# A change to a kernel

A Trainium2 kernel in raw Bass. Each change is traced through the code before it is run; then its result is given, and at the end why.

## The inputs

From the reference program:

~~~python
D_MODEL = 1024
BATCH = 1
SEQ = 256
DEPTH = 1
HEAD_DIM = 64
BRANCH_WIDTH = D_MODEL // 2
N_BRANCHES = 4
N_HEADS = BRANCH_WIDTH // HEAD_DIM
SSM_HEADS = N_HEADS
SSM_GROUPS = 2
SSM_STATE = 128
SSM_CONV = 4
SSM_CHUNK = 256
SSM_BC = SSM_GROUPS * SSM_STATE
SSM_CONV_DIM = BRANCH_WIDTH + 2 * SSM_BC
MOBA_BLOCK = 256
MOBA_TOPK = 3
MOBA_Q_CHUNK = 64
FOX_Q_BLOCK = 128
SWA_WINDOW = 128
SWA_KV_HEADS = 2
REL_BUCKETS = 32
REL_MAX_EXACT = REL_BUCKETS // 2
REL_MAX_DISTANCE = 1024
N_BIAS_HEADS = 2 * N_HEADS
D_FF = 256 * math.ceil(8 * D_MODEL / 3 / 256)
NORM_EPS = 1e-6
SPLIT_SIZES = (
    BRANCH_WIDTH,
    SSM_CONV_DIM,
    SSM_HEADS,
    3 * BRANCH_WIDTH,
    3 * BRANCH_WIDTH,
    N_HEADS,
    BRANCH_WIDTH,
    2 * SWA_KV_HEADS * HEAD_DIM,
    N_BRANCHES * D_MODEL,
)
D_IN_PROJ = sum(SPLIT_SIZES)
SPLIT_POINTS = [int(v) for v in np.cumsum(SPLIT_SIZES)[:-1]]
CHUNK = 64
Q_BLOCK = 128
N_MIX_HEADS = D_MODEL // HEAD_DIM
RWKV_DECAY_LORA = 64
def setup_inputs(seed=0):
    out = dict(first_inputs(seed))
    for name, value in second_inputs(seed + 1).items():
        if name != "x":
            out[name + "_2"] = value
    return out
def setup_inputs(seed=0):
    import zlib
    import numpy as np
    out = dict(_drawn_inputs(seed))
    spreads = {}
    factors = {'conv_b': 3.3,
     'sinks': 2.795,
     'rwkv_w2_2': 6.622,
     'rwkv_a0_2': 4.159,
     'rwkv_k_k_2': 118.866,
     'rwkv_k_a_2': 3.15,
     'rwkv_gn_g_2': 15.496,
     'rwkv_gn_b_2': 39.949,
     'mla_q_norm_g_2': 8.0,
     'mla_kv_norm_g_2': 8.0,
     'mla_q_qk_g_2': 8.0,
     'mla_k_qk_g_2': 8.0,
     'gdn_o_norm_g_2': 13.124,
     'ln_ffn_g_2': 3.564,
     'rwkv_r_k_2': 4.069}
    for name, (base, spread) in spreads.items():
        noise = np.random.default_rng([zlib.crc32(name.encode()), seed]).standard_normal(out[name].shape)
        drawn = base * np.exp(spread * noise) if base else spread * noise
        out[name] = jnp.asarray(drawn.astype(out[name].dtype))
    for name, factor in factors.items():
        out[name] = (out[name] * factor).astype(out[name].dtype)
    return out
~~~

## The kernel

This version passes the check below. Parts that the changes do not touch are left out, as marked.

~~~python
from contextlib import ExitStack
import concourse.bass as bass
from concourse import mybir
F32 = mybir.dt.float32
F32R = mybir.dt.float32r
I32 = mybir.dt.int32
ALU = mybir.AluOpType
ACT = mybir.ActivationFunctionType
AX_X = mybir.AxisListType.X
P = 128
S = 256
TT = S // P
D = 1024
KD = D // P
# ... lines 15 to 26 left out
LEVELS = 7
# ... lines 28 to 41 left out
JOBS = [("in1", i, j) for i in range(11) for j in range(2)]
JOBS += [("gate", i, j) for i in range(8) for j in range(2)]
# ... lines 44 to 50 stand in the diff
SPLIT_IN2 = 3
SPLIT = ("in1", "branch", "out1", "ffn1", "down1", "out2", "ffn2", "down2")
PIECE = 2048
PIECES = [(n, i, j) for n, i, w in CHUNKS if n in SPLIT or (n == "in2" and i < SPLIT_IN2)
# ... lines 55 to 57 left out
PIECE_AT = {p: k for k, p in enumerate(PIECES)}
GATE_PIECE = 2 * 512
GATE_PIECES = [(i, j) for i in range(8) for j in range(4)]
# ... lines 61 to 76 left out
P2COL, NP2 = columns(PARAMS2)
# ... lines 78 to 90 left out
    return sum(1 for p in PIECES[:PIECE_AT[kind, index, j] + 1] if p[0] in counted)
def norm_fills(n):
    return [(("norm", n, b), 4 + b) for b in range(4)]
def ring(names, banks, start=0):
    return [(name, banks[(start + k) % len(banks)]) for k, name in enumerate(names)]
HIGH = [4, 5, 6, 7]
ALL8 = [4, 5, 6, 7, 0, 1, 2, 3]
FILLS = norm_fills(0) + [(("table",), 4)]
# ... lines 99 to 106 left out
HALVES = [(0, 1), (2, 3), (4, 5)]
BY_B, BY_K = [[(kind, g) for both in HALVES for g in both] for kind in ("by_b", "by_k")]
# ... lines 109 to 112 left out
BETWEEN = {("rw", 1): [("av", 0), ("av", 1)], ("rw", 2): [("gq_r", 0), ("gq_r", 1)], ("rw", 3): [("gk_r", 0), ("gk_r", 1)],
           ("rw", 4): [("decay", g) for g in range(3)], ("rw", 5): [("beta", 0), ("beta", 1)],
           ("rw", 6): [("g_e",), ("g_k",)] + [("gkk", g) for both in HALVES for g in both],
           ("gd", 1): [("st",), ("gqk", 0), ("gqk", 1)], ("gd", 2): [("sa", 1), ("gqk", 2), ("gqk", 3)],
# ... lines 117 to 122 stand in the diff
        out += [(fam, "p", lv, g) for g in range(3)] + BETWEEN.get((fam, lv), [])
        out += [(fam, "t" if lv < LEVELS - 1 else "tt", lv, g) for g in range(3)] + AFTER.get((fam, lv), [])
# ... lines 125 to 134 stand in the diff
FILL_USES = []
_seen = [0] * 8
for _name, _b in FILLS:
    FILL_USES.append(_seen[_b])
    _seen[_b] += 1
def build(nc, x, weights, params, params2, consts, tables, rel_bias, norm_final, positions, table_dram, out):
    with ExitStack() as ctx:
        def sb(name, shape, dt=F32):
            return ctx.enter_context(nc.sbuf_tensor(name, shape, dt))
        sems = {}
        def sem(name):
            if name not in sems:
                sems[name] = ctx.enter_context(nc.semaphore(name))
            return sems[name]
        places = {}
        def placed(name, shape):
            places[name] = (nc.sbuf_base + 31) // 32 * 32
            return sb(name, shape)
        def over(name, place, at, shape):
            return nc.alloc_sbuf_tensor_at(name, [P] + shape, F32R, offset=places[place] + 4 * at)
        rings = [placed(f"weights{i}", [P, SLOT]) for i in range(NRING)]
        RING_LOW = [over(f"RING_LOW{i}", f"weights{i}", 0, [SLOT]) for i in range(NRING)]
        X = sb("X", [P, TT, D])
        HN = placed("HN", [P, TT, D])
# ... lines 159 to 165 stand in the diff
        STAT = sb("STAT", [P, 64])
        SM8 = placed("SM8", [P, 1792])
        DECAY_PARTS = over("DECAY_PARTS", "SM8", 1280, [512])
        PICK = [placed(f"PICK{i}", [P, NH]) for i in range(2)]
        PICK = [over(f"PICK_PARTS{i}", f"PICK{i}", 0, [NH]) for i in range(2)]
# ... lines 171 to 176 stand in the diff
        IN2_HIGH, IN2_LOW = over("IN2_HIGH", "ARENA", 11008, [KD, S]), over("IN2_LOW", "ARENA", 13056, [KD, S])
        W_HIGH = [[over(f"W_HIGH{b}{i}", "ARENA", at, [PIECE]) for i, at in enumerate(ats)]
# ... lines 179 to 202 left out
        P2 = BIAS[:, :, :].rearrange("p a b -> p (a b)")
# ... lines 204 to 206 left out
        def level_mask(lv, n=4):
# ... lines 208 to 242 left out
        A3, KK, GM, BON, GG, LW, G3, E3, T3 = [area(2816 + 768 * i, 3, S) for i in range(9)]
        GZ = area(9728, 12, S)
        GQ, GK, GV, GGT = [GZ[:, 3 * i:3 * i + 3, :] for i in range(4)]
        GKB = area(12800, 3, S)
        GKE, GQD, GKD = [area(13568 + 384 * i, 3, P) for i in range(3)]
        BTk, KTk, GKT = [HN[:, 0, 384 * i:384 * (i + 1)] if i < 2 else area(14720, 384) for i in range(3)]
        VT = HN[:, 1, 0:768].rearrange("p (c w) -> p c w", c=2)
        GVT = area(15104, 2, 384)
        GSQ = [GKB, area(13568, 3, S)]
        STRICT = {"rw": area(15872, NM, P), "gd": area(8192, NM, P)}
        CORNERS = area(15104, NM, HD)
        YE, YQ = area(15872, 3, S), area(16640, 3, S)
# ... lines 255 to 257 left out
        UM, VD = {"rw": UMR, "gd": UMG}, {"rw": VDR, "gd": VDG}
# ... lines 259 to 272 left out
        SQQ = area(19520, 8, QK)
# ... lines 274 to 280 stand in the diff
            return BK[FILLS[FILL_AT[name]][1]]
        def job_bank(job):
            return BK[JOB_AT[job] % 4]
        def fill_arrived(eng, name):
            eng.wait_ge(sem("fills_written"), FILL_AT[name] + 1)
            return bank_of(name)
        def fill_out(ins, name):
            ins.then_inc(sem(f"fill_out{FILLS[FILL_AT[name]][1]}"), 1)
        def wait_fill_out(eng, name):
            f = FILL_AT[name]
            eng.wait_ge(sem(f"fill_out{FILLS[f][1]}"), FILL_USES[f] + 1)
        def job_arrived(eng, job):
            eng.wait_ge(sem("jobs_written"), JOB_AT[job] + 1)
            return job_bank(job)
        def job_out(ins, job):
            ins.then_inc(sem(f"job_out{JOB_AT[job] % 4}"), 1)
        def wait_job_out(eng, job):
            j = JOB_AT[job]
            eng.wait_ge(sem(f"job_out{j % 4}"), j // 4 + 1)
        def piece_parts(k):
            kind, i, _ = PIECES[k]
# ... lines 302 to 325 left out
        def wait_piece_used(eng, k):
# ... lines 327 to 329 left out
            elif kind in ("ffn1", "ffn2", "in1", "in2"):
                eng.wait_ge(sem("jobs_written"), JOB_AT[kind, i, j] + 1)
            elif kind == "branch":
                eng.wait_ge(sem("jobs_written"), JOB_AT[kind, i, 2 * j + 1] + 1)
            elif kind in ("out1", "out2"):
                eng.wait_ge(sem("jobs_written"), JOB_AT[kind, i, 1] + 1)
            elif PIECES[k + 1:k + 2] and PIECES[k + 1][0] == kind:
                eng.wait_ge(sem(kind + "_pieces_read"), pieces_before(kind, i, j, (kind,)))
            else:
                eng.wait_ge(sem("fills_written"), FILL_AT[kind, 3] + 1)
# ... lines 340 to 345 left out
        def wait_gate_piece_used(eng, p):
            i, j = GATE_PIECES[p]
            if j == 3:
                eng.wait_ge(sem("jobs_written"), JOB_AT["gate", i, 1] + 1)
# ... lines 350 to 363 left out
        def _(sp):
# ... lines 365 to 371 stand in the diff
                if k == 0:
                    sp.wait_ge(sem("x0_in"), 16)
                if k == 1:
                    sp.wait_ge(sem("consts_in"), 16 * 3)
                src = weights[OFFSET[k]:OFFSET[k + 1]].rearrange("(p n) -> p n", p=P)
                if k == 0:
                    to, src = [a.rearrange("p (k n) -> p k n", k=KD) for a in (rings[0][:, 0:width], src)]
                    sp.dma_start(to[:, :, 0:256], src[:, :, 0:256]).then_inc(sem("first_weights_in"), 16)
                    sp.dma_start(to[:, :, 256:384], src[:, :, 256:384]).then_inc(sem("weights_in0"), 16)
                    continue
                if k == 2:
                    sp.dma_start(NF[:, :], norm_final).then_inc(sem("late_in"), 16)
                    sp.dma_start(POS[:, :], positions).then_inc(sem("late_in"), 16)
                sp.dma_start(rings[k % NRING][:, 0:width], src).then_inc(sem(f"weights_in{k % NRING}"), 16)
            for b in range(4):
                wait_fill_out(sp, ("down2", b))
# ... lines 388 to 390 left out
            sp.wait_ge(sem("out_stored"), 16 * 4)
# ... lines 392 to 411 left out
        def _(pe):
            state = {"fill": 0, "job": 0, "operand": None}
            def wait_operand(k):
                if state["operand"] is not None:
                    if k % 2 == 0:
                        wait_fill_out(pe, (*state["operand"], k // 2))
                    if k == KD - 1:
                        state["operand"] = None
            def open_fill(name):
                f = state["fill"]
                assert FILLS[f][0] == name, (FILLS[f], name)
                b = FILLS[f][1]
                if FILL_USES[f]:
                    pe.wait_ge(sem(f"fill_out{b}"), FILL_USES[f])
                return BK[b]
# ... lines 427 to 432 left out
            def close_fill(ins):
                state["fill"] += 1
                ins.then_inc(sem("fills_written"), 1)
            def open_job(job):
                j = state["job"]
                assert JOBS[j] == job, (JOBS[j], job)
                if j >= 4:
                    pe.wait_ge(sem(f"job_out{j % 4}"), j // 4)
                return BK[j % 4]
            def close_job(ins):
                state["job"] += 1
                ins.then_inc(sem("jobs_written"), 1)
            def chunk(kind, i, k, n):
# ... lines 446 to 453 stand in the diff
            def keep_running(n):
                j = state["job"]
                if j >= 4:
                    pe.wait_ge(sem(f"job_out{j % 4}"), j // 4)
                for _ in range(n):
                    pe.matmul(BK[j % 4][:, 0:P], ident, ident, start=True, stop=True)
            def norm_transposes(n, meanwhile):
# ... lines 461 to 464 left out
                for tt in range(TT):
                    keep_running(meanwhile[tt])
                    pe.wait_ge(sem(f"hn{tt}_ready"), n + 1)
                    for b in range(4):
# ... lines 469 to 474 left out
                        if tt == TT - 1:
                            ins.then_inc(sem("fills_written"), 1)
# ... lines 477 to 482 left out
            def product3(o, left, right, first=True, last=True, at=0):
                n = len(left[0])
                for k in range(n):
                    wait_operand(at + k)
                    for a, b in ((0, 0), (0, 1), (1, 0)):
                        ins = pe.matmul(o, left[a][k], right[b][k], start=(first and k == 0 and a + b == 0),
                                        stop=(last and k == n - 1 and a == 1))
                return ins
# ... lines 491 to 501 left out
            def f_job(kind, i, j):
                w = chunk(kind, i, KD, 4 * P)
                o = open_job((kind, i, j))
                for t in range(2):
                    ins = product_f(o[:, t * S:(t + 1) * S], w, (2 * j + t) * P)
                close_job(ins)
# ... lines 508 to 535 left out
            first = (FIRST_HIGH, FIRST_LOW)
# ... lines 537 to 539 left out
            for n, low in enumerate(("first_low_by_pool", "first_low_by_dve")):
                pe.wait_ge(sem(low), 1)
                ks = range(4 * n, 4 * n + 4)
# ... lines 543 to 742 left out
            def down(kind, high, low, nk, ready, fills):
# ... lines 744 to 747 left out
                def part(c, k, b):
                    t, (tt, dc) = 2 * c + k, divmod(b, 2)
                    w = split_piece(kind, c // 2, c % 2)
                    return product3(o[b][:, :], [[part[:, t, tt * P:(tt + 1) * P]] for part in (high, low)],
                                    [[part[:, k, dc * 512:(dc + 1) * 512]] for part in w],
                                    first=(t == 0), last=(t == nk - 1))
# ... lines 754 to 846 left out
            def row_sums(o, src):
                for c in range(2):
                    for t in range(3):
                        ins = pe.matmul(o[32 * c:32 * c + 32, :], HEADS[:, 32 * t:32 * t + 32], src[:, t, c * P:(c + 1) * P],
                                        start=(t == 0), stop=(t == 2))
                return ins
# ... lines 853 to 898 left out
            spread_rows([("kk_r", 0), ("kk_r", 1)], KROWS)
# ... lines 900 to 910 stand in the diff
                o = open_fill(name)
# ... lines 912 to 927 left out
            for spots in head_pairs("by_b"):
# ... lines 929 to 932 left out
                for q in range(2):
                    for o, n, m, c, h in spots:
                        pb, t = place(h)
                        a = c * P + q * HD
                        ins = pe.matmul(o[q * HD:(q + 1) * HD, n * S + P:(n + 1) * S], A3[pb:pb + HD, t, a:a + HD],
# ... lines 938 to 951 stand in the diff
                    pb, t = place(h)
# ... lines 953 to 957 left out
            def removed_values():
                for g in range(6):
                    wait_fill_out(pe, ("by_k", g))
                for c in range(2):
                    wait_fill_out(pe, ("v_T", c))
# ... lines 963 to 1077 left out
            def delta_after(lv):
# ... lines 1079 to 1081 left out
                elif lv == 2:
                    wait_fill_out(pe, ("sa", 1))
# ... lines 1084 to 1107 left out
            def inverse(fam, part, after=None):
                um, vd, turn = UM[fam], VD[fam], 0 if fam == "rw" else 1
                for lv in range(1, LEVELS - 1):
                    for g in range(3):
                        pe.wait_ge(sem("masked_by_pool"), 15 * turn + 3 * (lv - 1) + g + 1)
                        if lv == 1:
                            pe.wait_ge(sem("inverse_started"), 3 * turn + g + 1)
# ... lines 1115 to 1119 left out
                    for g in range(3):
                        wait_fill_out(pe, (fam, "p", lv, g))
                        if lv > 1:
                            pe.wait_ge(sem("turned_by_dve"), 15 * turn + 3 * (lv - 2) + g + 1)
# ... lines 1124 to 1129 stand in the diff
                    for n in range(4):
                        ins = pe.matmul(o[HD:P, n * HD:(n + 1) * HD], STRICT[fam][0:HD, 4 * g + n, HD:P], TMC[0:HD, 4 * g + n, :],
# ... lines 1132 to 1137 stand in the diff
                    o = open_fill((fam, "tt", LEVELS - 1, g))
                    for n in range(4):
# ... lines 1140 to 1150 stand in the diff
                wait_fill_out(pe, ("av", c))
            solve(("sa", 0), "rw", RR, 0)
            inverse("gd", delta_between, delta_after)
            wait_inverse("gd")
            for name in (("gv_T", 0), ("gv_T", 1), ("gk_T",)):
# ... lines 1156 to 1162 stand in the diff
                    if k == 0:
                        assert open_job(("out2", dc, tt)) is o
                        state["job"] += 1
# ... lines 1166 to 1172 stand in the diff
                elif k == 3 and tt == TT - 1:
                    ins.then_inc(sem("first_halves"), 1)
# ... lines 1175 to 1194 left out
            outputs([("o", 0), ("o", 1)], [(SA, GAT)], lambda t: GQD[:, t, :], ST)
# ... lines 1196 to 1201 stand in the diff
            for k in range(4, KD):
# ... lines 1203 to 1215 left out
            def hidden_tile(o, n, w, t, ks):
                return product3(o[:, n * S:(n + 1) * S], [[part[:, k, t * P:(t + 1) * P] for k in ks] for part in w],
                                [[part[:, k, :] for k in ks] for part in (OVER_HT, OVER_HN)],
                                first=(ks[0] == 0), last=(ks[-1] == KD - 1), at=ks[0])
# ... lines 1220 to 1254 left out
        def staged(job):
            if job == ("in2", 6, 0):
                return area(24320, 512)
            return (area(15872, 2, 512) if job[0:2] == ("in2", 4) else STG)[:, STAGED[job] % 2, :]
        @block.scalar
        def _(act):
# ... lines 1261 to 1300 left out
            def scale_second(m):
                act.wait_ge(sem("token_scales"), 2 * TOKEN_NORMS[m] + 2)
                src, scale = (HN, TWO_SCALES[:, 1, 1:2]) if m == 2 else (X, RSTD[:, 1:2])
                act.activation(HN[:, 1, 512:D], src[:, 1, 512:D], ACT.Copy, scale=scale).then_inc(sem("hn1_second"), 1)
            def split_high(k):
                if k >= len(PIECES):
                    return
                kind, i, _ = PIECES[k]
                slot, turn = weight_slots(kind, i)
                act.wait_ge(sem(f"weights_in{slot}"), 16 * turn)
# ... lines 1311 to 1316 left out
                elif PIECES[k] in FIRST_HIDDEN:
                    wait_piece_used(act, PIECE_AT["out2", 1, 0])
                elif PIECES[k] == ("ffn2", 1, 0):
                    act.wait_ge(sem("first_hidden_read"), 1)
                elif PIECES[k] == ("in1", 2, 0):
                    wait_piece_used(act, PIECE_AT["in1", 0, 0])
                elif k >= 2 and kind != "out2" and PIECES[k] != ("in1", 1, 0):
                    wait_piece_used(act, k - 2)
                act.activation(like_source(piece_parts(k)[0], k), piece_source(k), ACT.Copy).then_inc(sem("pieces_high"), 1)
# ... lines 1326 to 1334 left out
            def stage(job, reader):
                o = job_arrived(act, job)
                n = len(stage_readers)
# ... lines 1338 to 1344 stand in the diff
                if p >= len(GATE_PIECES):
                    return
                slot, turn = weight_slots("gate", GATE_PIECES[p][0])
                act.wait_ge(sem(f"weights_in{slot}"), 16 * turn)
                if p >= 2:
                    wait_gate_piece_used(act, p - 2)
                high, _, src = gate_parts(p)
                act.activation(high, src, ACT.Copy).then_inc(sem("gate_high"), 1)
            def conv_tap(n, release=True):
                job, half, _ = conv_tile(n)
# ... lines 1355 to 1362 left out
                    ins = act.activation(ACC[:, n % 2, :], src, ACT.Identity, bias=bias, scale=w[3])
# ... lines 1364 to 1370 stand in the diff
                act.wait_ge(sem("conv_sum"), n + 1)
                act.activation(TH[:, n % 2, :], ACC[:, n % 2, :], ACT.Tanh).then_inc(sem("conv_tanh"), 1)
# ... lines 1373 to 1381 left out
            def take_fill(name, dst, n, scale=1.0, rows=P):
                o = fill_arrived(act, name)
                fill_out(act.activation(dst, o[0:rows, 0:n], ACT.Copy, scale=scale), name)
            def flat(t):
                return t.rearrange("p a b -> p (a b)")
# ... lines 1387 to 1423 left out
            for tt in range(TT):
                o = job_arrived(act, ("in1", 10, tt))
                act.activation(SILZ[:, tt, :], o[:, :], ACT.Tanh, scale=0.5).then_inc(sem("z_tanh"), 1)
# ... lines 1427 to 1602 left out
            act.activation(LO[:, 1, :], LO[:, 1, :], ACT.Tanh, scale=0.5).then_inc(sem("lora_by_act"), 1)
# ... lines 1604 to 1623 left out
            act.activation(BETA, BETA, ACT.Tanh, scale=0.5).then_inc(sem("beta_tanh"), 1)
# ... lines 1625 to 1658 left out
            conv_tap(15)
# ... lines 1660 to 1686 stand in the diff
                    for g in range(3):
                        take_fill((fam, "p", lv, g), flat(PMC[:, 4 * g:4 * g + 4, :]), 256)
# ... lines 1689 to 1691 left out
                for g in range(3):
# ... lines 1693 to 1705 stand in the diff
                        take_fill(("av", c), RR[:, c, :], 384, -1.0)
                elif lv == 5:
# ... lines 1708 to 1712 left out
                    for q in range(2):
                        half = slice(q * HD, (q + 1) * HD)
# ... lines 1715 to 1721 left out
            def delta_between(lv):
# ... lines 1723 to 1729 stand in the diff
                    take_fill(("y", 1), YE[:, 2, :], S)
                elif lv == 3:
                    act.wait_ge(sem("decayed_by_pool"), 4)
                    for c in range(2):
                        take_fill(("gv_T", c), GVT[:, c, :], 384)
                    take_fill(("gk_T",), GKT, 384)
# ... lines 1736 to 1742 stand in the diff
            take_fill(("sa", 0), SA[:, 0, :], 384)
            inverse("gd", delta_between, delta_after)
# ... lines 1745 to 1750 left out
                act.activation(flat(GQ[:, a:b, :]), o[:, 0:(b - a) * S], ACT.Square).then_inc(sem("o_squares"), 1)
# ... lines 1752 to 1758 stand in the diff
            for tt in range(TT):
# ... lines 1760 to 1780 left out
        def _(dve):
# ... lines 1782 to 1788 left out
            def flat(t):
                return t.rearrange("p a b -> p (a b)")
# ... lines 1791 to 1850 left out
            def conv_taps(n):
                job, half, _ = conv_tile(n)
                w, _ = conv_weights(n)
# ... lines 1854 to 1865 left out
            def conv_out(n):
                dve.wait_ge(sem("conv_tanh"), n + 1)
                dve.scalar_tensor_tensor(out=conv_tile(n)[2], in0=TH[:, n % 2, :], scalar=1.0, in1=ACC[:, n % 2, :],
                                         op0=ALU.add, op1=ALU.mult).then_inc(sem("conv_done"), 1)
# ... lines 1870 to 2325 left out
            conv_taps(15)
# ... lines 2327 to 2337 stand in the diff
            dve.transpose(at[:, :, HD:P], at[:, :, 0:HD]).then_inc(sem("masks_turned"), 1)
            fill_arrived(dve, ("v_T", 1))
            for q in range(2):
                half = slice(q * HD, (q + 1) * HD)
# ... lines 2342 to 2346 left out
                link(dve.tensor_tensor(um, at, level_mask(0) if fam == "rw" else um, ALU.mult))
# ... lines 2348 to 2354 left out
            def turn(fam, lv, g):
# ... lines 2356 to 2362 left out
            def inverse(fam, part, after=None):
                for lv in range(1, LEVELS - 1):
# ... lines 2365 to 2367 left out
                    for g in range(3):
                        turn(fam, lv, g)
# ... lines 2370 to 2375 stand in the diff
                    dve.memset(UM[fam][HD:P, 4 * g:4 * g + 4, :], 0.0).then_inc(sem("halves_zeroed"), 1)
            def rwkv_between(lv):
# ... lines 2378 to 2410 left out
                elif lv == 6:
# ... lines 2412 to 2416 left out
                    dve.wait_ge(sem("first_masks_by_pool"), 2)
# ... lines 2418 to 2423 stand in the diff
                    r = rhs[:, 1, :].rearrange("p (t q w) -> p q t w", q=2, w=HD)[:, par]
                    src = o[:, 0:3 * HD].rearrange("p (t w) -> p t w", t=3)
                    fill_out(dve.tensor_tensor(r, r, src, ALU.subtract), (name, par))
            def inner_products(gs):
                dve.wait_ge(sem("decayed_by_pool"), 1)
                for g in gs:
                    m = GAT[:, 2 * g:2 * g + 2, :]
# ... lines 2431 to 2437 stand in the diff
                        ins = dve.tensor_scalar(ST[:, t, :], o[:, t * HD:(t + 1) * HD], GM[:, t, P - 1:P], EGC[:, t:t + 1],
# ... lines 2439 to 2452 left out
                elif lv == 4:
                    wait_fill_out(dve, ("gn_ss",))
                    dve.reciprocal(NROWS, NROWS).then_inc(sem("norm_rows"), 1)
                    for t in range(3):
# ... lines 2457 to 2463 stand in the diff
                    wait_fill_out(dve, ("av", 1))
                    subtract_state("r1", RR)
                elif lv == 4:
                    dve.wait_ge(sem("y2_split"), 1)
                    for name, a, b in ((("gn_r", 0), 0, 2), (("gn_r", 1), 2, 3)):
                        o = fill_arrived(dve, name)
# ... lines 2470 to 2489 stand in the diff
                    ins = dve.tensor_tensor(dst[:, 2 * g:2 * g + 2, :], o[:, :, q, :],
# ... lines 2491 to 2494 left out
            split_low(PIECE_AT["out2", 0, 0])
            o = fill_arrived(dve, ("gst",))
# ... lines 2497 to 2503 stand in the diff
                for n, t in enumerate(tiles):
                    ins = dve.scalar_tensor_tensor(out=GKB[:, t, :], in0=o[:, n * S:(n + 1) * S], scalar=prm2("o_norm"),
# ... lines 2506 to 2509 left out
            wait_fill_out(dve, ("o", 1))
# ... lines 2511 to 2522 stand in the diff
                dve.wait_ge(sem("y2_ready"), 2 + tiles[-1])
                dve.sem_inc(sem(f"fill_out{FILLS[FILL_AT[name]][1]}"), 1)
            last_low(2)
            wait_piece_used(dve, PIECE_AT["out2", 1, 0])
# ... lines 2527 to 2556 left out
        def _(pool):
# ... lines 2558 to 2657 left out
def kernel(**inputs):
# ... lines 2659 to 2676 left out
    r, k, v, zw_za, zg, lat, gd = np.split(w2, np.cumsum([384, 384, 384, 128, 128, 416]), axis=1)
    rw = np.concatenate([zw_za, zg, k, v, r], axis=1)
# ... lines 2679 to 2682 left out
        "gate": lambda i: k_tiles(splits["gate"][:, i * 512:(i + 1) * 512]),
# ... lines 2684 to 2709 left out
    for lv in range(LEVELS):
# ... lines 2711 to 2738 left out
    after = np.where(key >= t, 0.0, NEG)
# ... lines 2740 to 2759 left out
~~~

## The check

Each version is built for the chip and then run in the instruction-level simulator with its race detector on. The run must end, and the outputs must be finite and agree with the reference within bounds. A version can fail by a data race, a semaphore race, a deadlock, NaN or inf, wrong values, a read of memory that it has not written, or a refusal by the build. The simulator fills memory that was never written with NaN and refuses most reads of bytes that still belong to an earlier tile. The race detector takes semaphore waits and drains, with what follows from them, as order. Queue order serves between TensorE's matmuls and transposes, except in the row-tile case below; on another engine it does not order a compute instruction's write after an earlier compute instruction's read, whatever the distance. It also counts as data races, when nothing orders them, two engines on one PSUM bank and 32-partition quadrant, reads included; two matmuls from different row tiles of one tiling mode into one bank and quadrant; and two Pool instructions in which different Q7 cores both read or both write the same 16 partitions, the cores being counted from each operand's start partition. A wait on an engine's compute instruction covers its earlier compute instructions. Most reads of SBUF or PSUM bytes last written under another tensor's name are refused, padding included.

## Change 1, to the kernel above

~~~diff
--- before.py
+++ after.py
@@ -44,7 +44,7 @@
 JOBS += [("branch", i, j) for i in range(4) for j in range(4)]
 JOBS += [("out1", i, j) for i in range(2) for j in range(2)]
 JOBS += [("ffn1", i, j) for i in range(FF1_CHUNKS) for j in range(2)]
-JOBS += [("in2", i, j) for i in range(7) for j in range(3 if i == 3 else 2)]
+JOBS += [("in2", i, j) for i in range(7) for j in range({3: 3, 6: 1}.get(i, 2))]
 JOBS += [("out2", i, j) for i in range(2) for j in range(2)]
 JOBS += [("ffn2", i, j) for i in range(FF2_CHUNKS) for j in range(2)]
 JOB_AT = {j: k for k, j in enumerate(JOBS)}
@@ -117,6 +117,8 @@
            ("gd", 3): [("gn_mean", 0), ("gn_mean", 1), ("gqk", 4), ("gqk", 5)]}
 AFTER = {("gd", 1): [("r1", 0), ("r1", 1)], ("gd", 2): [("y", 0), ("y", 1)],
          ("gd", 3): [("gv_T", 0), ("gv_T", 1), ("gk_T",), ("gn_ss",)], ("gd", 4): [("gn_r", 0), ("gn_r", 1)]}
+GATE_FILL = {"rw": ("gate", 1), "gd": ("gate", 2)}
+GATE_BANK = JOB_AT["in2", 6, 0] % 4
 def inverse_fills(fam):
     out = []
     for lv in range(1, LEVELS):
@@ -125,10 +127,13 @@
     return out
 POST = [("du", 0), ("gst",), ("gr1", 0), ("gr1", 1), ("du", 1), ("o", 0), ("o", 1), ("o_ss",),
         ("o_r", 0), ("o_r", 1)]
-FILLS += [(("kk_r", 0), 5), (("kk_r", 1), 6), (("bonus", 0), 7), (("bonus", 1), 4), (("g_ss",), 5),
+FILLS += [(("kk_r", 0), 5), (("kk_r", 1), 6), (("bonus", 0), 7), (("bonus", 1), 4),
           (("b_T",), 6), (("k_T",), 7), (("v_T", 0), 4), (("v_T", 1), 6)]
-FILLS += list(zip(BY_B, (7, 4, 3, 0, 6, 7))) + [(("yM_T",), 4)]
-FILLS += ring(BY_K + inverse_fills("rw") + [("sa", 0)] + inverse_fills("gd"), [3, 0, 1, 5, 6, 7, 4, 2])
+FILLS += list(zip(BY_B, (7, 4, 3, 0, 6, 7))) + [(("g_ss",), 5), (("gate", 0), GATE_BANK), (("yM_T",), 4)]
+_lists = [BY_K + inverse_fills("rw"), [("sa", 0)] + inverse_fills("gd")]
+_banks = ring(_lists[0] + _lists[1], [3, 0, 5, 6, 7, 4, 2])
+FILLS += _banks[:len(_lists[0])] + [(GATE_FILL["rw"], GATE_BANK)]
+FILLS += _banks[len(_lists[0]):] + [(GATE_FILL["gd"], GATE_BANK)]
 FILLS += ring(POST, HIGH)
 FILLS += norm_fills(3) + [(("down2", b), 4 + b) for b in range(4)]
 FILL_AT = {name: k for k, (name, _) in enumerate(FILLS)}
@@ -159,7 +164,7 @@
         HT = placed("HT", [P, KD, S])
         PRM = sb("PRM", [P, NP1])
         CST = sb("CST", [P, NC])
-        NF = sb("NF", [P, D])
+        NF = placed("NF", [P, D])
         RELB = sb("RELB", [32, 2 * NH])
         POS = sb("POS", [P, TT], I32)
         BIAS = placed("BIAS", [P, 16, S])
@@ -171,6 +176,8 @@
         negident = sb("negident", [P, P])
         one_minus_mu = sb("one_minus_mu", [P, 11])
         ARENA = placed("ARENA", [P, 26112])
+        Y_RW_AT = (P2COL["uq"][0] + 7) // 8 * 8
+        Y_RW_LOW, Y_MLA_LOW = over("Y_RW_LOW", "BIAS", Y_RW_AT, [3, S]), over("Y_MLA_LOW", "NF", 0, [2, S])
         OVER_HT, OVER_HN = over("OVER_HT", "HT", 0, [KD, S]), over("OVER_HN", "HN", 0, [KD, S])
         MIX_LOW = over("MIX_LOW", "ARENA", 17408, [KD, S])
         FIRST_HIGH, FIRST_LOW = over("FIRST_HIGH", "BIAS", 0, [KD, S]), over("FIRST_LOW", "BIAS", KD * S, [KD, S])
@@ -274,7 +281,11 @@
         QTm, KTm = area(20288, MH, S), area(21312, MH, S)
         COS, SIN, ROT = area(22336, TT, 16), area(22368, TT, 16), area(19520, 4, 128)
         YM = NF[:, 0:512].rearrange("p (t w) -> p t w", t=TT)
-        YT2 = HT
+        Y_RW = P2[:, Y_RW_AT:Y_RW_AT + 3 * S].rearrange("p (t w) -> p t w", t=3)
+        Y_MLA = NF[:, 0:512].rearrange("p (t w) -> p t w", t=2)
+        Y_GD = HT[:, 5:8, :]
+        def y2_low(k):
+            return Y_RW_LOW[:, k, :] if k < 3 else Y_MLA_LOW[:, k - 3, :] if k < 5 else OVER_HT[:, k, :]
         HF2 = area(24576, 2, 512)
         BK = [ctx.enter_context(nc.psum_tensor(f"bank{i}", [P, 512], F32)) for i in range(8)]
         def bank_of(name):
@@ -365,7 +376,9 @@
             for k, (kind, i, width) in enumerate(CHUNKS):
                 if k >= NRING:
                     was, n = CHUNKS[k - NRING][0:2]
-                    if (was, n, 0) in PIECE_AT:
+                    if (was, n) == ("in2", 6):
+                        sp.wait_ge(sem("fills_written"), FILL_AT[GATE_FILL["gd"]] + 1)
+                    elif (was, n, 0) in PIECE_AT:
                         sp.wait_ge(sem("pieces_split"), max(PIECE_AT[p] for p in PIECES if p[:2] == (was, n)) + 1)
                     else:
                         sp.wait_ge(sem("jobs_written"), max(JOB_AT[j] for j in JOBS if j[:2] == (was, n)) + 1)
@@ -446,8 +459,8 @@
                 slot, turn = weight_slots(kind, i)
                 pe.wait_ge(sem(f"weights_in{slot}"), 16 * turn)
                 return rings[slot][:, 0:k * n].rearrange("p (k n) -> p k n", k=k)
-            def product_f(o, w, a, n=P):
-                for k in range(KD):
+            def product_f(o, w, a, n=P, ks=range(KD)):
+                for k in ks:
                     wait_operand(k)
                     ins = pe.matmul(o, w[:, k, a:a + n], HT[:, k, :], start=(k == 0), stop=(k == KD - 1))
                 return ins
@@ -900,11 +913,8 @@
             f_job("in2", 5, 1)
             pe.wait_ge(sem("heads_done"), NP + MH)
             head_sums([("bonus", 0), ("bonus", 1)], T3, "rw_squares", 2)
-            f_job("in2", 6, 0)
-            pe.wait_ge(sem("gdn_squares"), 2)
-            o = open_fill(("g_ss",))
-            row_sums(o[:, 0:P], GSQ[0])
-            close_fill(row_sums(o[:, P:2 * P], GSQ[1]))
+            last_chunk = chunk("in2", 6, KD, 512)
+            close_job(product_f(open_job(("in2", 6, 0))[:, 0:S], last_chunk, 0))
             pe.wait_ge(sem("rw_factors"), 1)
             pe.wait_ge(sem("factors_by_pool"), 1)
             for name, src in ((("b_T",), A3), (("k_T",), K3)):
@@ -938,14 +948,18 @@
                                         ARENA[pb:pb + HD, 3584 + t * S + a:3584 + t * S + a + P], start=True, stop=True)
                         if q == 1 and n == 1:
                             close_fill(ins)
-            f_job("in2", 6, 1)
+            pe.wait_ge(sem("gdn_squares"), 2)
+            o = open_fill(("g_ss",))
+            row_sums(o[:, 0:P], GSQ[0])
+            close_fill(row_sums(o[:, P:2 * P], GSQ[1]))
+            wait_job_out(pe, ("in2", 6, 0))
+            close_fill(product_f(open_fill(("gate", 0))[:, 0:S], last_chunk, P))
             o = open_fill(("yM_T",))
             for j in range(2):
                 for tt in range(TT):
                     ins = pe.transpose(o[:, j * S + tt * P:j * S + (tt + 1) * P],
                                        YM[:, tt, j * P:(j + 1) * P], ident)
             close_fill(ins)
-            wait_job_out(pe, ("in2", 6, 0))
             both = ARENA[:, 2048:2048 + 2 * 1536].rearrange("p (q w) -> p q w", q=2)
             for spots in head_pairs("by_k"):
                 for o, n, m, c, h in spots:
@@ -1124,6 +1138,10 @@
                         close_fill(block_products(open_fill((fam, "t", lv, g)), g, um, PMC))
                     if after:
                         after(lv)
+                gate = GATE_FILL[fam]
+                wait_fill_out(pe, ("gate", gate[1] - 1))
+                gate_out, first, second = bank_of(gate)[:, 0:S], 2, 2 if fam == "rw" else 5
+                product_f(gate_out, last_chunk, (gate[1] + 1) * P, ks=range(first))
                 for g in range(3):
                     wait_fill_out(pe, (fam, "t", LEVELS - 2, g))
                     o = open_fill((fam, "p", LEVELS - 1, g))
@@ -1132,6 +1150,8 @@
                                         start=True, stop=True)
                     close_fill(ins)
                 part(LEVELS - 1)
+                if fam == "gd":
+                    product_f(gate_out, last_chunk, (gate[1] + 1) * P, ks=range(first, second))
                 for g in range(3):
                     wait_fill_out(pe, (fam, "p", LEVELS - 1, g))
                     pe.wait_ge(sem("turned_by_dve"), 15 * turn + 12 + g + 1)
@@ -1140,11 +1160,12 @@
                         ins = pe.matmul(o[0:HD, n * HD:(n + 1) * HD], PMC[HD:P, 4 * g + n, :], um[HD:P, 4 * g + n, :],
                                         start=True, stop=True)
                     close_fill(ins)
+                assert FILLS[state["fill"]][0] == gate
+                close_fill(product_f(gate_out, last_chunk, (gate[1] + 1) * P, ks=range(second, KD)))
             def wait_inverse(fam):
                 for g in range(3):
                     wait_fill_out(pe, (fam, "tt", LEVELS - 1, g))
                 pe.wait_ge(sem("halves_zeroed"), 3 if fam == "rw" else 6)
-            wait_job_out(pe, ("in2", 6, 1))
             inverse("rw", rwkv_between)
             wait_inverse("rw")
             for c in range(2):
@@ -1156,7 +1177,8 @@
                 wait_fill_out(pe, name)
             solve(("du", 0), "gd", GVT, 0)
             for b in range(4):
-                pe.wait_ge(sem(f"fill_out{b}"), sum(bank == b for _, bank in FILLS))
+                if b != GATE_BANK:
+                    pe.wait_ge(sem(f"fill_out{b}"), sum(bank == b for _, bank in FILLS))
             def out2(dc, tt, ks):
                 o = job_bank(("out2", dc, tt))
                 for k in ks:
@@ -1166,7 +1188,7 @@
                     j, n = divmod(k, 4)
                     w = split_piece("out2", dc, j)
                     pe.wait_ge(sem("y2_split"), max(2, k - 2))
-                    ins = product3(o[:, :], [[part[:, k, tt * P:(tt + 1) * P]] for part in (OVER_HN, OVER_HT)],
+                    ins = product3(o[:, :], [[part[:, tt * P:(tt + 1) * P]] for part in (OVER_HN[:, k, :], y2_low(k))],
                                    [[part[:, n, :]] for part in w], first=(k == 0), last=(k == KD - 1), at=k)
                 if k == KD - 1:
                     ins.then_inc(sem("jobs_written"), 1)
@@ -1196,6 +1218,7 @@
             out2(1, 0, range(4))
             pe.wait_ge(sem("o_squares"), 2)
             close_fill(row_sums(open_fill(("o_ss",))[:, 0:P], GQ))
+            wait_fill_out(pe, GATE_FILL["gd"])
             out2(1, 1, range(4))
             pe.wait_ge(sem("norm_rows"), 4)
             spread_rows([("o_r", 0), ("o_r", 1)], KROWS)
@@ -1338,7 +1361,8 @@
                 if n >= 2:
                     act.wait_ge(sem(stage_readers[n - 2][0]), stage_readers[n - 2][1])
                 stage_readers.append(reader)
-                act.activation(staged(job), o[:, :], ACT.Copy)
+                n = S if job == ("in2", 6, 0) else 2 * S
+                act.activation(staged(job)[:, 0:n], o[:, 0:n], ACT.Copy)
                 return o
             stage_readers = []
             def gate_high(p):
@@ -1364,7 +1388,7 @@
                 else:
                     ins = act.activation(ACC[:, n % 2, :], src, ACT.Copy, scale=w[3])
                 ins.then_inc(sem("conv_tap"), 1)
-                if half and release:
+                if (half or job == ("in2", 6, 0)) and release:
                     act.wait_ge(sem("conv_tap"), n + 1)
                     act.sem_inc(sem(f"job_out{JOB_AT[job] % 4}"), 1)
             def conv_tanh(n):
@@ -1660,27 +1684,26 @@
             act.wait_ge(sem("conv_done"), 14)
             for src, dst in zip((GQ, GK), GSQ):
                 act.activation(dst[:, :, :], src[:, :, :], ACT.Square).then_inc(sem("gdn_squares"), 1)
+            take_fill(("b_T",), BTk, 384)
+            take_fill(("k_T",), KTk, 384)
             conv_tanh(14)
+            for c in range(2):
+                take_fill(("v_T", c), VT[:, c, :], 384)
             conv_tanh(15)
             conv_tap(16)
-            take_fill(("b_T",), BTk, 384)
-            take_fill(("k_T",), KTk, 384)
-            for c in range(2):
-                take_fill(("v_T", c), VT[:, c, :], 384)
+            def gate_tanh(n):
+                o = fill_arrived(act, ("gate", n))
+                act.activation(GGT[:, n, :], o[:, 0:S], ACT.Tanh, scale=0.5).then_inc(sem("gg_tanh"), 1)
             for g in range(6):
-                if g == 2:
-                    act.activation(GGT[:, 0, :], job_bank(("in2", 6, 0))[:, S:2 * S], ACT.Tanh, scale=0.5)\
-                        .then_inc(sem("gg_tanh"), 1)
-                elif g == 4:
+                if g == 4:
                     conv_tanh(16)
                 o = fill_arrived(act, ("by_b", g))[:, :].rearrange("p (n q w) -> p n q w", n=2, q=2)
                 act.activation(STRICT["rw"][:, 2 * g:2 * g + 2, :], o[:, :, 1, :], ACT.Copy).then_inc(sem("strict_by_act"), 1)
                 fill_out(act.activation(MB[:, 2 * g:2 * g + 2, :], o[:, :, 0, :], ACT.Copy), ("by_b", g))
             row_roots(("g_ss",), GROWS, 2 * P, 1.0, 0)
             act.activation(SPARE, SMALL[0], ACT.Tanh)
-            o = job_arrived(act, ("in2", 6, 1))
-            act.activation(flat(GGT[:, 1:3, :]), o[:, :], ACT.Tanh, scale=0.5).then_inc(sem("gg_tanh"), 1)
-            take_fill(("yM_T",), flat(YT2[:, 3:5, :]), 512)
+            gate_tanh(0)
+            take_fill(("yM_T",), flat(Y_MLA), 512)
             def inverse(fam, part, after=None):
                 turn = 0 if fam == "rw" else 1
                 for lv in range(1, LEVELS - 1):
@@ -1693,13 +1716,14 @@
                     o = fill_arrived(act, (fam, "p", LEVELS - 1, g))
                     fill_out(act.activation(flat(PMC[HD:P, 4 * g:4 * g + 4, :]), o[HD:P, 0:256], ACT.Copy),
                              (fam, "p", LEVELS - 1, g))
-                part(LEVELS - 1)
                 act.wait_ge(sem("turned_by_dve"), 15 * turn + 15)
                 act.activation(VD[fam][HD:P, :, :], UM[fam][HD:P, :, :], ACT.Copy).then_inc(sem("halves_by_act"), 1)
+                part(LEVELS - 1)
                 for g in range(3):
                     o = fill_arrived(act, (fam, "tt", LEVELS - 1, g))
                     fill_out(act.activation(flat(VD[fam][0:HD, 4 * g:4 * g + 4, :]), o[0:HD, 0:256], ACT.Copy, scale=-1.0),
                              (fam, "tt", LEVELS - 1, g))
+                gate_tanh(turn + 1)
             def rwkv_between(lv):
                 if lv == 1:
                     for c in range(2):
@@ -1723,7 +1747,7 @@
                 if lv == 2:
                     take_fill(("sa", 1), SA[:, 1, :], 384)
                 elif lv == 4:
-                    act.activation(OVER_HN[:, 3:5, :], YT2[:, 3:5, :], ACT.Copy).then_inc(sem("y2_high"), 1)
+                    act.activation(OVER_HN[:, 3:5, :], Y_MLA, ACT.Copy).then_inc(sem("y2_high"), 1)
             def delta_after(lv):
                 if lv == 2:
                     take_fill(("y", 0), flat(YE[:, 0:2, :]), 512)
@@ -1736,7 +1760,7 @@
                     row_roots(("gn_ss",), NROWS, P, 1.0 / HD, 1)
                 elif lv == 5:
                     act.wait_ge(sem("y2_ready"), 1)
-                    act.activation(OVER_HN[:, 0:3, :], YT2[:, 0:3, :], ACT.Copy).then_inc(sem("y2_high"), 1)
+                    act.activation(OVER_HN[:, 0:3, :], Y_RW, ACT.Copy).then_inc(sem("y2_high"), 1)
                     split_high(out2)
             out2 = PIECE_AT["out2", 0, 0]
             inverse("rw", rwkv_between)
@@ -1752,7 +1776,7 @@
             row_roots(("o_ss",), KROWS, P, 1.0 / HD, 0)
             for t in range(3):
                 act.wait_ge(sem("y2_ready"), 2 + t)
-                act.activation(OVER_HN[:, 5 + t, :], YT2[:, 5 + t, :], ACT.Copy).then_inc(sem("y2_high"), 1)
+                act.activation(OVER_HN[:, 5 + t, :], Y_GD[:, t, :], ACT.Copy).then_inc(sem("y2_high"), 1)
             for k in range(out2 + 3, out2 + 6):
                 split_high(k)
             norm_gains(3, (0, 1))
@@ -2327,11 +2351,11 @@
             conv_out(14)
             conv_out(15)
             conv_taps(16)
-            dve.wait_ge(sem("gg_tanh"), 1)
-            job_out(dve.scalar_tensor_tensor(out=GGT[:, 0, :], in0=GGT[:, 0, :], scalar=1.0,
-                                             in1=job_bank(("in2", 6, 0))[:, S:2 * S], op0=ALU.add, op1=ALU.mult),
-                    ("in2", 6, 0))
-            conv_out(16)
+            def gate_factor(n):
+                dve.wait_ge(sem("gg_tanh"), n + 1)
+                m = GGT[:, n, :]
+                fill_out(dve.scalar_tensor_tensor(out=m, in0=m, scalar=1.0, in1=bank_of(("gate", n))[:, 0:S],
+                                                  op0=ALU.add, op1=ALU.mult), ("gate", n))
             eyes = bc(EYES.unsqueeze(1), [P, 4, HD])
             dve.wait_ge(sem("selectors_by_act"), 1)
             at = prm2("levels", P, 4 * P).rearrange("p (l w) -> p l w", l=4)
@@ -2370,6 +2394,7 @@
                     if after:
                         after(lv)
                 part(LEVELS - 1)
+            def zero_halves(fam):
                 dve.wait_ge(sem("halves_by_act"), 1 if fam == "rw" else 2)
                 for g in range(3):
                     fill_arrived(dve, (fam, "tt", LEVELS - 1, g))
@@ -2418,6 +2443,9 @@
                     for g in range(3):
                         wait_fill_out(dve, ("gkk", 2 * g + 1))
                         start_inverse("gd", g)
+                        if g == 0:
+                            zero_halves("rw")
+                    gate_factor(1)
             def subtract_state(name, rhs):
                 for par in range(2):
                     o = fill_arrived(dve, (name, par))
@@ -2431,7 +2459,9 @@
                     o = fill_arrived(dve, ("gqk", g))[:, 0:2 * P].rearrange("p (n w) -> p n w", n=2)
                     fill_out(dve.tensor_tensor(m, o, m, ALU.mult), ("gqk", g))
             def delta_between(lv):
-                if lv == 1:
+                if lv == 6:
+                    zero_halves("gd")
+                elif lv == 1:
                     dve.wait_ge(sem("decay_exp"), 3)
                     o = fill_arrived(dve, ("st",))
                     for t in range(3):
@@ -2457,7 +2487,7 @@
                         dve.scalar_tensor_tensor(out=YE[:, t, :], in0=YE[:, t, :], scalar=prm2("gn_g", t),
                                                  in1=GG[:, t, :], op0=ALU.mult, op1=ALU.mult)
                     dve.wait_ge(sem("y2_high"), 1)
-                    dve.tensor_tensor(OVER_HT[:, 3:5, :], YT2[:, 3:5, :], OVER_HN[:, 3:5, :].bitcast(F32), ALU.subtract)\
+                    dve.tensor_tensor(Y_MLA_LOW[:, :, :], Y_MLA, OVER_HN[:, 3:5, :].bitcast(F32), ALU.subtract)\
                         .then_inc(sem("y2_split"), 1)
             def delta_after(lv):
                 if lv == 1:
@@ -2470,20 +2500,18 @@
                         e = flat(YE[:, a:b, :])
                         fill_out(dve.tensor_tensor(e, e, o[:, 0:(b - a) * S], ALU.mult), name)
                         wait_fill_out(dve, name)
-                    dve.tensor_tensor(YT2[:, 0:3, :], YE[:, :, :], BON[:, :, :], ALU.add).then_inc(sem("y2_ready"), 1)
+                    dve.tensor_tensor(Y_RW, YE[:, :, :], BON[:, :, :], ALU.add).then_inc(sem("y2_ready"), 1)
                 elif lv == 5:
                     dve.wait_ge(sem("y2_high"), 2)
-                    dve.tensor_tensor(OVER_HT[:, 0:3, :], YT2[:, 0:3, :], OVER_HN[:, 0:3, :].bitcast(F32), ALU.subtract)\
+                    dve.tensor_tensor(Y_RW_LOW[:, :, :], Y_RW, OVER_HN[:, 0:3, :].bitcast(F32), ALU.subtract)\
                         .then_inc(sem("y2_split"), 1)
             for g in range(3):
                 dve.wait_ge(sem("strict_by_act"), 2 * g + 2)
                 start_inverse("rw", g)
+            conv_out(16)
             wait_fill_out(dve, ("g_ss",))
             dve.reciprocal(GROWS, GROWS).then_inc(sem("norm_rows"), 1)
-            dve.wait_ge(sem("gg_tanh"), 2)
-            job_out(dve.scalar_tensor_tensor(out=flat(GGT[:, 1:3, :]), in0=flat(GGT[:, 1:3, :]), scalar=1.0,
-                                             in1=job_bank(("in2", 6, 1))[:, :], op0=ALU.add, op1=ALU.mult),
-                    ("in2", 6, 1))
+            gate_factor(0)
             for g in range(6):
                 o = fill_arrived(dve, ("by_k", g))[:, :].rearrange("p (n q w) -> p n q w", n=2, q=2)
                 for q, dst, mask in ((1, SK, "strict"), (0, MK, "incl")):
@@ -2497,7 +2525,9 @@
             fill_out(dve.tensor_copy(flat(ST), o[:, 0:3 * HD]), ("gst",))
             wait_fill_out(dve, ("gv_T", 1))
             subtract_state("gr1", GVT)
+            gate_factor(2)
             split_low(PIECE_AT["out2", 1, 0])
+            wait_fill_out(dve, ("gate", 2))
             for name, tiles in ((("o", 0), (0, 1)), (("o", 1), (2,))):
                 o = fill_arrived(dve, name)
                 dve.wait_ge(sem("o_squares"), name[1] + 1)
@@ -2511,12 +2541,12 @@
             dve.reciprocal(KROWS, KROWS).then_inc(sem("norm_rows"), 1)
             def last_low(t):
                 dve.wait_ge(sem("y2_high"), 3 + t)
-                dve.tensor_tensor(OVER_HT[:, 5 + t, :], YT2[:, 5 + t, :], OVER_HN[:, 5 + t, :].bitcast(F32), ALU.subtract)\
+                dve.tensor_tensor(OVER_HT[:, 5 + t, :], Y_GD[:, t, :], OVER_HN[:, 5 + t, :].bitcast(F32), ALU.subtract)\
                     .then_inc(sem("y2_split"), 1)
             for name, tiles in ((("o_r", 0), (0, 1)), (("o_r", 1), (2,))):
                 o = fill_arrived(dve, name)
                 for n, t in enumerate(tiles):
-                    ins = dve.tensor_tensor(YT2[:, 5 + t, :], GKB[:, t, :], o[:, n * S:(n + 1) * S], ALU.mult)
+                    ins = dve.tensor_tensor(Y_GD[:, t, :], GKB[:, t, :], o[:, n * S:(n + 1) * S], ALU.mult)
                     ins.then_inc(sem("y2_ready"), 1)
                     if t:
                         last_low(t - 1)
~~~

### Trace

1. Hunks in order.
- `JOBS`: in2 chunk 6 has one job instead of two, so later job indices shift.
- `GATE_FILL`, `GATE_BANK`: three new fills ("gate",0..2) in one low bank. `g_ss` moves after BY_B. The ring loses bank 1.
- `NF` becomes placed. `Y_RW`/`Y_RW_LOW` lie over BIAS, `Y_MLA`/`Y_MLA_LOW` over NF, `Y_GD` over HT tiles 5 to 7.
- SP: the chunk that replaces in2 6 waits on the last gate fill.
- PE: `product_f` takes `ks`. The second in2 6 job is removed, `g_ss` moves, and gate products stand inside `inverse`. `out2` reads `y2_low`, and several waits change.
- ACT: narrower stage, release in `conv_tap(16)`, b_T/k_T/v_T copies earlier, `gate_tanh`, and `part(6)` after the halves.
- DVE: `gate_factor`, `zero_halves` split out, `conv_out(16)` later, new y2 destinations.

2. Bank numbers. Jobs before in2: 22 + 16 + 16 + 4 + 2·FF1_CHUNKS. FF1_CHUNKS is not printed. D_FF is 2816, and two halves in 512-column chunks give 11, hence 80. in2 then sits at 80..93: chunk 3 has 86 to 88, chunk 5 has 91 and 92, chunk 6 has 93. 93 % 4 = 1, which is the bank dropped from the ring, so the count agrees with the edit. out2 becomes 94..97, in banks 2, 3, 0, 1.

3. Does a removed wait leave bank 2 open? BY_K takes 3,0,5,6,7,4, and ("rw","p",1,0) takes bank 2. The last job there is 90. Formerly the second in2 6 job waited for its release through `open_job`, and that is gone. Before gate 0, PE now executes `wait_job_out(pe, ("in2", 6, 0))`. That increment is ACT's `act.sem_inc` in `conv_tap(16)`, after `act.wait_ge(sem("conv_tap"), n + 1)`, so it follows ACT's earlier stage reads. By the release rule the conv jobs are released on ACT, so job 90's reader is covered. Later, `open_job` of job 94 needs job_out2 >= 23, which job 90 supplies; job 97 needs job_out1 >= 24, which job 93 supplies.

4. Bank 1 through its three fills. Gate 0: `open_fill` plus the job wait above. ACT `gate_tanh(0)` reads, then gg_tanh = 1; DVE `gate_factor(0)` waits 1, reads and calls `fill_out`. PE writes gate 1 only after `wait_fill_out(pe, ("gate", gate[1] - 1))`, which follows both readers. Gate 2 goes the same way from gate 1. PE, ACT and DVE therefore never meet on the bank. out2 (1,1) writes bank 1 after `wait_fill_out(pe, GATE_FILL["gd"])`, and the summed loop skips only that bank.

5. Accumulation. rw: ks 0..1, then range(2,2) is empty, then 2..7. gd: 0..1, 2..4, 5..7. Start falls at k = 0 and stop at 7, each once. A start clears the written-bits of its whole bank on the quadrants that it writes, as the Trainium skill's PSUM page says, but the fills between use other banks. Columns: job at 0, gate 0 at P, gate 1 at 2P, gate 2 at 3P, matching the old `(2 * j + t) * P`. All GGT tiles are made.

6. Fill order against the `open_fill` assertion. PE: by_b, g_ss, gate 0, yM_T, by_k, rw inverse, gate 1 (asserted), sa 0, gd inverse, gate 2. FILLS has the same sequence. `g_ss` in bank 5 meets no BY_B bank (7,4,3,0,6,7).

7. Does g_ss, read later, lose its inputs? GSQ lies at 12800..14336. ACT's printed copies of fills meanwhile go to HN (BTk, KTk, VT), STRICT rw at 15872 and MB. MB's place is left out, so that part cannot be checked. GKB and GKE are derived from normalised keys, which follow the g_ss rows.

8. Deadlock around the conv tail. ACT takes b_T and k_T before `conv_tanh(14)`. DVE's `conv_out(14)` waits for that tanh, so the fills must not need DVE work after it. PE waits `rw_factors` and `factors_by_pool`, whose producers are left out; the printed DVE tail after `conv_taps(15)` contains no such increment. v_T 1 in bank 6 needs b_T out, which ACT has done. DVE `conv_out(16)` waits conv_tanh 17, given at g = 4 of ACT's loop, after DVE's `conv_taps(16)`. `start_inverse` needs strict_by_act 6, which needs nothing from `conv_out(16)`.

9. Deadlock around `zero_halves("rw")`. DVE enters after gkk 1 is out, waits halves_by_act >= 1, then the three tt fills. ACT now issues the halves before `part(6)`, and needs only turned_by_dve 15, from levels 1 to 5. With seven banks, tt 0 reuses g_k's bank, tt 1 gkk 0's, tt 2 gkk 1's. DVE has waited for gkk 1; the consumers of g_k and gkk 0 come earlier in their lists. gkk 2..5 open on banks of p 0, p 1, p 2 and g_e. PE reaches tt without DVE's remaining gd starts. `gate_factor(1)` then needs `gate_tanh(1)`, after ACT's tt copies, which also do not wait for DVE. gd: `delta_between(6)` is met once, with no fills of its own.

10. Memset ordering. DVE earlier wrote UM in `turn`; queue order would not order the memset. PE's tt product waits turned_by_dve, and DVE waits for tt by `fill_arrived`, so the write precedes. ACT's read is before halves_by_act. halves_zeroed reaches 3 and then 6, as `wait_inverse` asks.

11. HT must survive until gate 2. Y_RW and Y_MLA left it. `Y_GD` is written after `wait_fill_out(dve, ("gate", 2))`, which follows PE's last HT read. That wait also covers GGT tiles 0..2 before the output product.

12. The new homes. ACT writes Y_MLA over YM's bytes, after `fill_arrived` for yM_T, so PE's transposes have finished. DVE then writes `Y_MLA_LOW` in place after y2_high >= 1, and PE reads it under that name. `Y_RW` is written as BIAS and read as BIAS; `Y_RW_LOW` is written after y2_high 2 and read by PE after y2_split 2. Offsets are multiples of 32 bytes, since 8 columns of 4 bytes make 32. Y_RW takes 768 columns from uq rounded up. SQQ to QTm is 768 = 8·96, hence QK = 96, and with four heads and a two-tile latent uq would also be 768. A rounding of up to 7 columns could reach the next parameter; the columns are left out, so this stays a small open risk. NF's original values were already overwritten by YM in the passing version.

13. SP. The wait for gate 2's `fills_written` holds back only the chunk NRING after in2 6. PE, up to gate 2, uses `last_chunk`, already loaded; nothing printed before it needs the held chunk.

14. Staging. For in2 6, n = S after the index n has been used, and the copy reads only the 256 columns that the product wrote.

15. Weighing. No fault closes against the printed lines. The riskiest new access is the gate product in bank 1 inside `inverse`, closed by `wait_fill_out(pe, ("gate", gate[1] - 1))`; next is Y_RW over the parameters, whose neighbours are not printed. The forecast is that the version passes.

Verdict before the run: it passes the check (chance of passing: 75 in 100).

### Result

The version passed the check. It also gave the right result on a Trainium2 chip.

## Why change 1 passed

A near version failed with a data race:

~~~text
RaceCondition: Single-core race (core 0)
READ(ARENA) without proper synchronization with prior op WRITE(ARENA) which is DVE instruction #833, but this READ is only synchronized with DVE instructions through #832.
Prior Instruction I-10304 : DVE TensorScalarPtr wait:S[gg_tanh]>=3 out=[dt.float32@ARENA_set+12544:[[26112, 128], [1, 256]]] in=[dt.float32@ARENA_set+12544:[[26112, 128], [1, 256]], 1, dt.float32@bank1_set:[[512, 128], [1, 256]]] op0=AluOpType.add reverse0=False op1=AluOpType.mult reverse1=False apply_transpose=False is_tensor_scalar_addr=False is_scalar_tensor_tensor=True is_tensor_tensor_scan=False negate_second_output=False  update:S[fill_out1]++1
[cut]
~~~

From that version to this one:

~~~diff
--- before.py
+++ after.py
@@ -2528,4 +2528,5 @@
             gate_factor(2)
             split_low(PIECE_AT["out2", 1, 0])
+            wait_fill_out(dve, ("gate", 2))
             for name, tiles in ((("o", 0), (0, 1)), (("o", 1), (2,))):
                 o = fill_arrived(dve, name)
~~~

The near version breaks at the third gate tile. `gate_factor(2)` has DVE rewrite `GGT[:, 2, :]`, and shortly afterwards the output loop works on ("o", 0) and ("o", 1). The line between them is `wait_fill_out(dve, ("gate", 2))`. Gate 2 is the last fill on bank 1, so the line waits for `fill_out1` to reach the number of that bank's fills, and the factor instruction itself supplies the last increment. The number is not printed, since some earlier fills are left out.

The near version lacks only that line. Its message names the write: DVE #833, `wait:S[gg_tanh]>=3`, bank1, `update:S[fill_out1]++1`, at ARENA 12544. `GGT` starts at 9728 + 9·256 = 12032, and tile 2 starts 512 later, at 12544. The reader was synchronized only through #832. It is cut from the message; likely it is the DVE output product for tile 2, or an instruction feeding it.

The rule comes from the message, and the Trainium skill's VectorE page agrees: on DVE, program order alone does not make a read see an earlier write, and a semaphore does. The `Y_GD` writes come after PE's last gate read of `HT` even without that wait, since `gate_factor(2)` first waits for `gg_tanh`, which ACT raises only after the gate 2 fill has arrived. What the near version would do on the chip was not run.

The trace in hindsight. The forecast was right. Two false details of the trace are these, and neither changes the outcome. Step 5 has rw pass through an empty `range(2,2)`, but the middle product stands under `if fam == "gd"`, so rw never makes that call. Step 13 says that SP's wait holds back only one chunk, but SP issues its loop in order, so the chunks behind it are held too. Step 11 decided it: it quotes `wait_fill_out(dve, ("gate", 2))` and says the wait covers GGT tiles 0..2 before the output product, which is the line the near version lacks. Step 15 ranks bank 1 first instead, a choice of emphasis. The message confirms step 2's bank 1 (job 93, 93 % 4 = 1), though `FF1_CHUNKS` was inferred.

Steps resting on left-out lines include 2 (`FF1_CHUNKS`), 3 (the release of job 90), 7 (MB's place), 8 (the producers of `rw_factors` and `factors_by_pool`), 9 (the consumers of `g_k` and `gkk`), 10 (`turn`), 12 (the width of uq) and 13 (`NRING`). The pass shows that none of these led to a failure in the simulator; the chip run also gave the right result.

To carry over. When a change moves an in-place DVE update close to a later DVE read of the same tile, look for a semaphore wait between them that covers that very update, and count its value.
